# A change to a kernel

A Trainium2 kernel in Tile. Each change is traced through the code before it is run; then its result is given, and at the end why.

## The inputs

From the reference program:

~~~python
D_MODEL = 1024
BATCH = 1
SEQ = 1024
DEPTH = 1
DEC_BATCH = 8
DEC_SEQ = 8
PAST_LEN = 1024
PAGE_SIZE = 128
N_META = 16
ATTN_HEADS = 4
HEAD_DIM = 64
V_DIM = 2 * HEAD_DIM
ATTN_WIDTH = ATTN_HEADS * V_DIM
CONV_WIDTH = D_MODEL - ATTN_WIDTH
QK_COLS = ATTN_HEADS * 2 * HEAD_DIM
IN_COLS = 2 * QK_COLS + ATTN_WIDTH + 3 * CONV_WIDTH
CONV_K = 3
D_FF = 2816
Q_BLOCK = 128
RMS_EPS = 1e-6
SUBLN_EPS = 1e-5
NEG_INF = -1e30
kernel_name = "hymba_diffattn_shortconv_macaron_step"
_drawn_inputs = setup_inputs
def setup_inputs(seed: int = 0) -> dict:
    key = jax.random.key(seed)
    ks = jax.random.split(key, 32)
    n_pages = PAST_LEN // PAGE_SIZE
    n_used = DEC_BATCH * n_pages
    n_pool = n_used + n_used // 4
    f32 = jnp.float32
    def nrm(k, shape, scale):
        return jax.random.normal(k, shape, f32) * scale
    def gain(k):
        return 1.0 + nrm(k, (DEPTH, D_MODEL), 0.05)
    page_table = jax.random.permutation(ks[0], n_pool)[:n_used].reshape(DEC_BATCH, n_pages).astype(jnp.int32)
    return {
        "x_prompt": nrm(ks[1], (BATCH, SEQ, D_MODEL), 1.0),
        "x_sample": nrm(ks[2], (DEC_BATCH, DEC_SEQ, D_MODEL), 1.0),
        "cache_k": nrm(ks[3], (DEPTH, n_pool, PAGE_SIZE, ATTN_HEADS, 2, HEAD_DIM), 1.0),
        "cache_v": nrm(ks[4], (DEPTH, n_pool, PAGE_SIZE, ATTN_HEADS, V_DIM), 1.0),
        "state_conv": nrm(ks[5], (DEPTH, DEC_BATCH, CONV_K - 1, CONV_WIDTH), 1.0),
        "page_table": page_table,
        "meta_tokens": nrm(ks[6], (N_META, D_MODEL), 1.0),
        "ffn1_pre_g": gain(ks[7]),
        "ffn1_w_gate": nrm(ks[8], (DEPTH, D_MODEL, D_FF), D_MODEL ** -0.5),
        "ffn1_w_up": nrm(ks[9], (DEPTH, D_MODEL, D_FF), D_MODEL ** -0.5),
        "ffn1_w_down": nrm(ks[10], (DEPTH, D_FF, D_MODEL), D_FF ** -0.5),
        "ffn1_post_g": gain(ks[11]),
        "mix_pre_g": gain(ks[12]),
        "w_in": nrm(ks[13], (DEPTH, D_MODEL, IN_COLS), D_MODEL ** -0.5),
        "lambda_q1": nrm(ks[14], (DEPTH, HEAD_DIM), 0.1),
        "lambda_k1": nrm(ks[15], (DEPTH, HEAD_DIM), 0.1),
        "lambda_q2": nrm(ks[16], (DEPTH, HEAD_DIM), 0.1),
        "lambda_k2": nrm(ks[17], (DEPTH, HEAD_DIM), 0.1),
        "subln_g": 1.0 + nrm(ks[18], (DEPTH, V_DIM), 0.05),
        "conv_w": nrm(ks[19], (DEPTH, CONV_K, CONV_WIDTH), CONV_K ** -0.5),
        "w_out": nrm(ks[20], (DEPTH, D_MODEL, D_MODEL), D_MODEL ** -0.5),
        "mix_post_g": gain(ks[21]),
        "ffn2_pre_g": gain(ks[22]),
        "ffn2_w_gate": nrm(ks[23], (DEPTH, D_MODEL, D_FF), D_MODEL ** -0.5),
        "ffn2_w_up": nrm(ks[24], (DEPTH, D_MODEL, D_FF), D_MODEL ** -0.5),
        "ffn2_w_down": nrm(ks[25], (DEPTH, D_FF, D_MODEL), D_FF ** -0.5),
        "ffn2_post_g": gain(ks[26]),
    }
def setup_inputs(seed=0):
    import zlib
    import numpy as np
    out = dict(_drawn_inputs(seed))
    spreads = {}
    factors = {'lambda_q1': 8.0, 'subln_g': 2.692, 'ffn2_post_g': 3.556}
    for name, (base, spread) in spreads.items():
        noise = np.random.default_rng([zlib.crc32(name.encode()), seed]).standard_normal(out[name].shape)
        drawn = base * np.exp(spread * noise) if base else spread * noise
        out[name] = __import__('jax').numpy.asarray(drawn.astype(out[name].dtype))
    for name, factor in factors.items():
        out[name] = (out[name] * factor).astype(out[name].dtype)
    return out
~~~

## The kernel

This version passes the check below. Parts that the changes do not touch are left out, as marked.

~~~python
import math
from contextlib import ExitStack, nullcontext
import concourse.bass as bass
import concourse.tile as tile
from concourse import mybir
from concourse._compat import with_exitstack
F32 = mybir.dt.float32
F32R = mybir.dt.float32r
I32 = mybir.dt.int32
AF = mybir.ActivationFunctionType
ALU = mybir.AluOpType
AX = mybir.AxisListType
P = 128
D = 1024
C = D // P
N_META, SEQ = 16, 1024
TP = N_META + SEQ
DB, DT = 8, 8
TS = DB * DT
T = TP + TS
G = 276
HT = 2 * G
# ... lines 23 to 29 stand in the diff
NQ = 512
PAIRS = [(0, 1), (4, 5), (2, 3), (6, 7), (8, 9), (10, 11),
         (16, 20), (17, 21), (12, 13), (18, 22), (19, 23), (14, 15)]
K_ID, K_MASK, K_MNEW, K_E, K_SEL, K_SGN = 0, 128, 640, 960, 1024, 1088
K_W = 1090
@with_exitstack
def hybrid_step(ctx: ExitStack, tc: tile.TileContext, ins, outs, n_pool):
    nc = tc.nc
    pool = lambda name, bufs, space=None: ctx.enter_context(
        tc.tile_pool(name=name, bufs=bufs, **({"space": space} if space else {})))
# ... lines 40 to 42 left out
    dram = pool("dram", 1, bass.MemoryType.DRAM)
    sync, act, dve, gp = nc.sync, nc.scalar, nc.vector, nc.gpsimd
    uid = [0]
    def nm(s):
        uid[0] += 1
        return f"{s}_{uid[0]}"
    f32 = lambda ap: ap.bitcast(F32)
    def enter_psum(**banks):
        entered = []
        for tag, n in banks.items():
            guard = tc.tile_pool(name=f"ps_{tag}", bufs=1, space=bass.MemoryType.PSUM, reuse_waits="tile")
            entered.append((tag, n, guard, guard.__enter__()))
        return [g for _, _, g, _ in entered], {tag: (p, n) for tag, n, _, p in entered}
# ... lines 56 to 58 left out
    FFN_BANKS = {"mm": 6, "st": 2}
    MIX_BANKS = {"qk": 3, "fl": 1, "po": 2, "sa": 2}
    ps_guard, psum = enter_psum(**FFN_BANKS)
    def bank(tag):
        p, n = psum[tag]
        return p.tile([P, 512], F32, tag=tag, name=nm(tag), bufs=n)
    W = mem.tile([P, 7168], F32R, name="W")
    WR = mem.tile([P, 2560], F32, name="WR")
    wset = W.rearrange("p (j h n) -> p j h n", j=7, h=2)
    wraw = WR[:, :2048].rearrange("p (q n) -> p q n", q=4)
    lay = {}
    def enter_layout():
        guard = tc.tile_pool(name="layout", bufs=1, reuse_waits="tile")
        m = guard.__enter__()
        X = [m.tile([P, 15456], F32R, tag=f"X{p}", name=nm("X")) for p in range(2)]
        Y = [m.tile([P, C * HT], F32, tag=f"Y{p}", name=nm("Y")) for p in range(2)]
        lay.update(guard=guard, pool=m, X=X, Y=Y,
                   x14=[x.rearrange("p (j k t) -> p j k t", j=14, k=4) for x in X],
                   xs=[x.rearrange("p (s h t) -> p s h t", s=14, h=2) for x in X],
# ... lines 78 to 87 stand in the diff
    gp.memset(onesD, 1.0 / D)
    misc = const.tile([P, 13], F32, name="misc")
    pt = const.tile([1, DB * NPG], I32, name="pt")
    G_F1PRE, G_F1POST, G_MPRE, G_MPOST, G_F2PRE, G_F2POST = range(6)
    eps_r = const.tile([P, 1], F32, name="eps_r")
    dve.memset(eps_r, RMS_EPS)
# ... lines 94 to 96 left out
    lr = const.tile([P, 2], F32, name="lr")
    sgn = const.tile([P, 1], F32, name="sgn")
    ls = const.tile([P, 2], F32, name="ls")
    def other_constants():
        sync.dma_start(misc, ins["misc"])
        sync.dma_start(pt, ins["page_table"])
# ... lines 103 to 108 stand in the diff
    hid = [[dram.tile([P, HT], F32, name=f"hid{f}_{p}") for p in range(2)] for f in range(NF)]
    q_spill = [dram.tile([P, T], F32, name=f"q_spill{h}") for h in range(H)]
    k_spill = [dram.tile([P, T], F32, name=f"k_spill{h}") for h in range(H)]
    v_spill = dram.tile([H, P, 9, DV], F32, name="v_spill")
    o_spill = [dram.tile([P, T], F32, name=f"o_spill{k}") for k in range(H)]
    c_spill = [dram.tile([P, T], F32, name=f"c_spill{k}") for k in range(4)]
    last_pe, last_dma = [None], [None]
    def dma(dst, src):
        got = sync.dma_start(dst, src)
        last_dma[0] = got.ins
        return got
    def in_turn(f, *args):
        if last_pe[0] is None:
            return f(*args)
        with tc.issue_after(last_pe[0]):
            return f(*args)
    def three(ps, lh, ll, rh, rl, first, last, **kw):
        nc.tensor.matmul(ps, lh, rh, start=first, stop=False, **kw)
        nc.tensor.matmul(ps, lh, rl, start=False, stop=False, **kw)
        last_pe[0] = nc.tensor.matmul(ps, ll, rh, start=False, stop=last, **kw).ins
    def halves(hi, lo, raw, on):
        act.activation(hi, raw, AF.Copy)
        on.tensor_tensor(lo, raw, f32(hi), op=ALU.subtract)
    def temp(tag, n=G, bufs=1):
        return lay["pool"].tile([P, n], F32, tag=tag, name=nm(tag), bufs=bufs)
    def small_tile(tag, shape, bufs=3):
        return small.tile(shape, F32, tag=tag, name=nm(tag), bufs=bufs)
    tables = [None]
    def log_exp():
        if tables[0] == "log_exp":
            return nullcontext()
        tables[0] = "log_exp"
        load = act.preload_act_table_set("natural_log_exp_and_others")
        return tc.issue_after(tc.keep_in_program_order(load).ins)
    def rsqrt(r, ss_ps, q, eps_t, eps):
        with log_exp():
            act.activation(q, ss_ps, AF.Ln, bias=eps_t)
        act.activation(r, q, AF.Exp, scale=-0.5)
        act.activation(q, r, AF.Square, scale=0.5 ** 0.5)
        dve.scalar_tensor_tensor(q, ss_ps, eps, q, op0=ALU.add, op1=ALU.mult)
        dve.scalar_tensor_tensor(r, q, 1.5, r, op0=ALU.subtract, op1=ALU.mult, reverse0=True)
    def mean_r(r, ss):
        for g in range(2):
# ... lines 152 to 205 stand in the diff
        a11, a12, a22, a21 = [wraw[:, q, :] for q in range(4)]
        a3 = WR[:, 2048:2560]
        if n == 0:
            dve.tensor_tensor(a3, a11, a21, op=ALU.add)
        elif n == 1:
            dve.tensor_tensor(a21, a21, a22, op=ALU.add)
        elif n == 2:
            dve.tensor_tensor(a11, a11, a21, op=ALU.add)
        elif n == 5:
            dve.tensor_tensor(a12, a12, a11, op=ALU.add)
        halves(wset[:, n, 0, :], wset[:, n, 1, :], (a11, a21, a11, a12, a3, a12, a22)[n], dve)
    STEPS = [("a", J_P1), ("b", J_Q5), ("a", J_Q6), ("c", J_P2), ("a", J_Q7), ("b", J_P3), ("a", J_Q4)]
    def product(ps, p, j, first):
        x14 = lay["x14"][p]
        for k in range(4):
# ... lines 221 to 231 stand in the diff
            weights_of(src(order[0]))
# ... lines 233 to 241 stand in the diff
                tag, j = STEPS[n]
                first = tag not in banks
                if first:
                    banks[tag] = bank("mm")[:, :G]
                in_turn(product, banks[tag], p, j, first)
                use(n, banks[tag])
            def last(step=step, change=change):
                step(6)
                if change:
                    weights_piece(6)
                    order.pop(0)
                    if order:
                        weights_of(src(order[0]))
            for n in range(6):
                step(n)
                if n == 0 and pending:
# ... lines 258 to 270 stand in the diff
                t = temp(("n1", "n5", "u")[n], bufs=2 if n == 0 else 1)
                act.activation(t, ps, AF.Copy)
                setattr(self, ("n1", "n5", "u")[n], t)
            elif n == 3:
                dve.tensor_tensor(self.n1, ps, self.n1, op=ALU.add)
                self.c11(self.n1)
            elif n == 4:
                dve.scalar_tensor_tensor(self.n5, ps, -1.0, self.n5, op0=ALU.mult, op1=ALU.subtract)
                self.c22(self.n5)
            elif n == 5:
                dve.tensor_tensor(self.u, ps, self.u, op=ALU.add)
                self.c12(self.u)
            else:
                self.c21(ps)
        def c11(self, t):
            pass
        c12 = c22 = c11
    def times_r(t, p, g, on):
        on.tensor_tensor(t, t, lay["R"][p][:, g * G:g * G + G], op=ALU.mult)
# ... lines 290 to 324 stand in the diff
            for i in range(n):
                s = slice(i * 256 + dd * P, i * 256 + dd * P + P)
                t = slice(g * G, g * G + G)
# ... lines 328 to 341 stand in the diff
            todo = [(p, i, f) for p in range(2) for i, f in enumerate(blocks[b + 1])]
            w = wt.pop(n)
            for p in range(2):
                for dd in range(2):
                    for g in range(2):
                        ps = in_turn(sums, p, w, dd, g, b)
                        y = yv[p][:, 2 * q + dd, g * G:g * G + G]
                        if b == 0:
                            act.activation(y, ps, AF.Copy)
                        else:
                            dve.tensor_tensor(y, y, ps, op=ALU.add)
                m = max(2 * q + p - 2, 0), max(2 * q + p - 1, 0)
# ... lines 354 to 459 stand in the diff
            dma(ident, ins["consts"][:, K_ID:K_ID + P])
        v = Y[1][:, 1152 * (h % 2):][:, :1152].rearrange("p (j e) -> p j e", j=9)
        for j0, j1, n in ((0, 4, P), (4, 8, P), (8, 9, 80)):
            ps = bank("st")
            for j in range(j0, j1):
                nc.tensor.transpose(ps[:n, (j - j0) * P:(j - j0 + 1) * P], x[:, j * P:j * P + n], ident)
            act.activation(v[:n, j0:j1, :], ps[:n, :(j1 - j0) * P].rearrange("p (j e) -> p j e", j=j1 - j0), AF.Copy)
        dma(v_spill[h, :, 0:8, :], v[:, 0:8, :])
        dma(v_spill[h, :80, 8, :], v[:80, 8, :])
    cu = Y[0][:, 0:1106]
    cy = [Y[0][:, 1106 + 1104 * n:][:, :1104] for n in range(2)]
    cs = [Y[0][:, 3314 + 80 * n:][:, :80].rearrange("p (b q) -> p b q", b=DB) for n in range(2)]
    rr = [Y[1][:, HT * p:HT * p + HT] for p in range(2)]
    co = [Y[1][:, 2208 + HT * n:][:, :HT] for n in range(4)]
    def conv_ready(j):
        taps = [misc[:, j * 3 + t:j * 3 + t + 1] for t in range(3)]
        y, us = cy[j % 2], cs[j % 2]
        dve.tensor_scalar(y[:, :TP], cu[:, 0:TP], taps[0], None, op0=ALU.mult)
        for t in (1, 2):
            dve.scalar_tensor_tensor(y[:, :TP], cu[:, t:TP + t], taps[t], y[:, :TP], op0=ALU.mult, op1=ALU.add)
        dma(us[:, :, 0:2], ins["state"][j])
        v3 = lambda ap: ap.rearrange("p (b q) -> p b q", b=DB)
        gp.tensor_copy(us[:, :, 2:10], v3(cu[:, 2 + TP:2 + T]))
        yy = v3(y[:, TP:T])
        dve.tensor_scalar(yy, us[:, :, 0:8], taps[0], None, op0=ALU.mult)
        for t in (1, 2):
            dve.scalar_tensor_tensor(yy, us[:, :, t:t + 8], taps[t], yy, op0=ALU.mult, op1=ALU.add)
        for p in range(2):
            gp.tensor_tensor(y[:, p * HT:p * HT + HT], y[:, p * HT:p * HT + HT], lay["R"][p], op=ALU.mult)
        dma(outs["conv_p"][j], cu[:, TP:TP + 2])
        dma(outs["conv_s"][j], us[:, :, 8:10])
    class Product(Parts):
        def __init__(self, j, p):
            self.j, self.p = j, p
        def into(self, g):
            return cu[:, 2 + self.p * HT + g * G:][:, :G]
        def c12(self, t):
            if (self.j, self.p) == (0, 0):
                gp.memset(cu[:, 0:2], 0.0)
                for i in range(2):
                    gp.tensor_tensor(rr[i], lay["R"][i], lay["R"][i], op=ALU.mult)
            dve.tensor_tensor(t, t, self.n5, op=ALU.mult)
            gp.tensor_tensor(self.into(1), t, rr[self.p][:, G:], op=ALU.mult)
        def c21(self, ps):
            dve.scalar_tensor_tensor(self.n1, ps, -1.0, self.n1, op0=ALU.mult, op1=ALU.mult)
            gp.tensor_tensor(self.into(0), self.n1, rr[self.p][:, :G], op=ALU.mult)
            if self.p == 1:
                conv_ready(self.j)
    class Gated(Parts):
        def __init__(self, j, p):
            self.j, self.p = j, p
            self.o = [co[2 * p], co[2 * p + 1]]
        def put(self, n, g, t):
            y = cy[n][:, self.p * HT + g * G:][:, :G]
            gp.tensor_tensor(self.o[n][:, g * G:g * G + G], t, y, op=ALU.mult)
        def c11(self, t):
            self.put(0, 0, t)
        def c22(self, t):
            self.put(1, 1, t)
        def c12(self, t):
            self.put(0, 1, t)
        def c21(self, ps):
            dve.scalar_tensor_tensor(self.o[1][:, :G], ps, -1.0, cy[1][:, self.p * HT:][:, :G], op0=ALU.mult, op1=ALU.mult)
            for n in range(2):
                dma(c_spill[self.j + n][:, self.p * HT:self.p * HT + HT], self.o[n])
    def mixer_unit(u, p):
# ... lines 526 to 532 stand in the diff
    mix_guard = tc.tile_pool(name="mix", bufs=1, reuse_waits="tile")
    mix = mix_guard.__enter__()
    def ring(name, n, w, dt=F32):
        return [mix.tile([P, w], dt, tag=f"{name}{x}", name=nm(name)) for x in range(n)]
    kpages, vpages = ring("kp", 8, 512), ring("vp", 8, 512)
# ... lines 538 to 543 left out
    ks = ring("ks", 1, 320)[0].rearrange("p (h k) -> p h k", h=H)
# ... lines 545 to 554 left out
    gp.memset(onesV, 1.0 / DV)
# ... lines 556 to 560 left out
    dma(cst, ins["consts"])
    def load_qk(h):
        ql, kl, qh, kh = Q[h % 2]
        for lo, hi, src in ((ql, qh, q_spill[h]), (kl, kh, k_spill[h])):
            dma(f32(lo), src[:, :TP])
            halves(hi, lo, f32(lo), dve)
    def load_v(h):
        dma(vbuf[h % 2][:, 0:8, :], v_spill[h, :, 0:8, :])
        dma(vbuf[h % 2][:N_META, 8, :], v_spill[h, :N_META, 8, :])
    load_qk(0)
    load_v(0)
    def mixer_constants():
        lamv, lt = of(tq, "t").rearrange("p (n d) -> p n d", n=4), of(tq, "t")[:, :128].rearrange("p (n d) -> p n d", n=2)
        dma(lamv, ins["lams"].to_broadcast([P, 4, DH]))
        dve.tensor_tensor(lt, lamv[:, 0::2, :], lamv[:, 1::2, :], op=ALU.mult)
        dve.tensor_reduce(ls, lt, op=ALU.add, axis=AX.X)
        act.activation(ls, ls, AF.Exp)
        dve.memset(lr[:, 0:1], 1.0)
        dve.scalar_tensor_tensor(lr[:, 1:2], ls[:, 1:2], -LAMBDA_INIT, ls[:, 0:1], op0=ALU.add, op1=ALU.subtract)
        dve.scalar_tensor_tensor(sgn, cst[:, K_SGN + 1:K_SGN + 2], lr[:, 1:2], cst[:, K_SGN:K_SGN + 1],
                                 op0=ALU.mult, op1=ALU.add)
    mixer_constants()
    def sample_inputs():
        gp.memset(qs_t, 0.0)
        for h in range(H):
            t = of(tq, "t")[:, :TS]
            dma(t, q_spill[h][:, TP:T])
            for m in range(2):
                r = slice(m * DH, (m + 1) * DH)
# ... lines 590 to 594 left out
    def sub_norm(po, ps, n, dst):
        sq, r, q, o = [of(tq, "t")[:, :n] for _ in range(4)]
        act.activation(sq, po, AF.Square)
        nc.tensor.matmul(ps, onesV, sq, start=True, stop=True)
# ... lines 599 to 601 left out
    def prompt_jobs(h):
# ... lines 603 to 605 left out
        def scores(qi):
            rows = N_META if qi == 0 else P
# ... lines 608 to 633 left out
        def weights(got):
            rows, nk, npc, p, mx = got
# ... lines 636 to 647 left out
        def flip(aw, qi):
            rows = N_META if qi == 0 else P
# ... lines 650 to 741 left out
    def sample_gather(pair):
        ps = bank("sa")
        for h in range(H):
            last_pe[0] = nc.tensor.matmul(ps[:, h * 16:h * 16 + 16], s_ob[:, h * DV:(h + 1) * DV],
                                          cst[:, K_SEL + 16 * h:K_SEL + 16 * h + 16], start=True, stop=True).ins
# ... lines 747 to 755 left out
    def stage(kind, *at):
        in_turn({"s": sample_scores, "w": sample_weights, "v": sample_values, "g": sample_gather}[kind], *at)
# ... lines 758 to 762 left out
    for p_ in range(last_pair):
        turns += [("v", p_, 0), ("g", p_ - 1) if p_ else None, ("s", p_ + 1, 0), ("v", p_, 1), None, ("s", p_ + 1, 1),
                  ("w", p_ + 1)]
    turns += [("v", last_pair, 0), ("g", last_pair - 1), ("v", last_pair, 1), ("g", last_pair)]
    turns = [t for t in turns if t]
    jobs = [job for h in range(H) for job in prompt_jobs(h)]
# ... lines 769 to 773 left out
    for step, job in enumerate(jobs):
        if step % 9 == 4 and step // 9 + 1 < H:
            load_qk(step // 9 + 1)
            load_v(step // 9 + 1)
        running = advance(running, [job])
        while turns and (n_turns - len(turns)) * 32 < (step - 1) * n_turns:
            stage(*turns.pop(0))
    while running:
# ... lines 782 to 784 left out
    sps = bank("sa")
    sq, r, q, o = [of(tq, "t")[:, :256] for _ in range(4)]
    act.activation(sq, o_t, AF.Square)
    nc.tensor.matmul(sps[:, :256], onesV, sq, start=True, stop=True)
    rsqrt(r, sps[:, :256], q, eps_s, SUBLN_EPS)
    dve.scalar_tensor_tensor(o, o_t, sub_g, r, op0=ALU.mult, op1=ALU.mult)
    for h in range(H):
        dma(o_spill[h][:, TP:T], o[:, h * TS:h * TS + TS])
    leave(ps_guard)
    mix_guard.__exit__(None, None, None)
    ps_guard, psum = enter_psum(**FFN_BANKS)
# ... lines 796 to 806 stand in the diff
    import concourse.bacc as bacc
    nc = bacc.Bacc("TRN2", target_bir_lowering=False, num_devices=1)
    ins = {k: nc.dram_tensor(f"in_{k}", v.shape, mybir.dt.from_np(v.dtype), kind="ExternalInput").ap()
           for k, v in arrays.items()}
    shapes = {"k_t": (H, P, T), "v_t": (H, P, T), "conv_p": (4, P, 2), "conv_s": (4, P, DB, 2)}
    shapes |= {f"y{i}": (P, C, HT) for i in range(2)}
    outs = {k: nc.dram_tensor(f"out_{k}", s, F32, kind="ExternalOutput").ap() for k, s in shapes.items()}
    with tile.TileContext(nc, schedule_with_timeline_sim=True) as tc:
        hybrid_step(tc, ins, outs, n_pool)
    return nc
def _lay_out(np, i):
    f = np.float32
    g = lambda a: np.ascontiguousarray(a)
    x = np.concatenate([i["meta_tokens"], i["x_prompt"][0], i["x_sample"].reshape(TS, D)], 0)
    xt = x.T.reshape(C, P, T).transpose(1, 0, 2)
    a = {f"x{n}": g(xt[:, :, n * HT:(n + 1) * HT]) for n in range(2)}
    cols = lambda w: w.reshape(C, P, -1, P).transpose(2, 1, 0, 3).reshape(-1, P, 1024)
    quarters = lambda u, v: np.stack([u[..., :NQ], u[..., NQ:], v[..., NQ:], v[..., :NQ]], -2)
    rows = lambda w: g(w.reshape(-1, P, 4, 256).transpose(2, 1, 0, 3).reshape(4, P, -1))
# ... lines 826 to 837 stand in the diff
                                  i["subln_g"][0].reshape(P, 1)], 1))
    a["lams"] = g(np.stack([i[f"lambda_{k}"][0] for k in ("q1", "k1", "q2", "k2")])[None])
    a["page_table"] = g(i["page_table"].reshape(1, DB * NPG))
    n_pool = i["cache_k"].shape[1]
    a["cache_k"] = g(i["cache_k"][0].reshape(n_pool, PAGE, H, P).transpose(0, 3, 2, 1).reshape(n_pool, P, 512))
    a["cache_v"] = g(i["cache_v"][0].reshape(n_pool, PAGE, 512))
    a["state"] = g(i["state_conv"][0].reshape(DB, 2, 4, P).transpose(2, 3, 0, 1))
    c = np.zeros((P, K_W), f)
    r = np.arange(P)
    c[:, K_ID:K_ID + P] = np.eye(P)
    neg = f(-8e30)
    c[:, K_MASK + 384:K_MASK + 512] = np.where(r[None, :] <= r[:, None], 0, neg)
    q = r % 8
    odd = r % 32 // 16
    t = np.arange(80) - 16
    for pair in range(DB // 2):
        ok = (t[None, :] // 8 == (2 * pair + odd)[:, None]) & (t[None, :] >= 0) & (t[None, :] % 8 <= q[:, None])
        c[:, K_MNEW + pair * 80:K_MNEW + pair * 80 + 80] = np.where(ok, 0, neg)
    c[:, K_E:K_E + 64] = (odd * 32 + r // 32 * 8 + q)[:, None] == np.arange(64)[None, :]
    e = np.arange(16)[None, :]
# ... lines 858 to 863 left out
def kernel(**inputs):
    import numpy as np
    from concourse.bass_utils import run_bass_kernel_spmd
    arrays, n_pool = _lay_out(np, {k: np.asarray(v) for k, v in inputs.items()})
    nc = _launch(arrays, n_pool)
    r = run_bass_kernel_spmd(nc, [{f"in_{k}": v for k, v in arrays.items()}], core_ids=[0]).results[0]
    g = lambda k: r[f"out_{k}"]
    y = np.concatenate([g(f"y{n}") for n in range(2)], 2).transpose(2, 1, 0).reshape(T, D)
    kt = g("k_t").transpose(2, 0, 1).reshape(T, H, 2, DH)
    v = g("v_t").transpose(2, 0, 1)
    cp = g("conv_p").transpose(2, 0, 1).reshape(2, 512)
    cs = g("conv_s").transpose(2, 3, 0, 1).reshape(DB, 2, 512)
    c = np.ascontiguousarray
    return (c(y[N_META:TP][None]), c(y[TP:].reshape(DB, DT, D)),
            c(kt[:TP][None, None]), c(v[:TP][None, None]), c(cp[None, None]),
            c(kt[TP:].reshape(1, DB, DT, H, 2, DH)), c(v[TP:].reshape(1, DB, DT, H, DV)), c(cs[None]))
~~~

## The check

Each version is built for the chip and then run in the instruction-level simulator with its race detector on. The run must end, and the outputs must be finite and agree with the reference within bounds. A version can fail by a data race, a semaphore race, a deadlock, NaN or inf, wrong values, a read of memory that it has not written, or a refusal by the build. The simulator fills memory that was never written with NaN and refuses most reads of bytes that still belong to an earlier tile. Tile gives a tile its slot at its first write; tiles of one tag take their slots in the order in which the code first writes them, while other ready work may be reordered; a deadlock over slots is found when the kernel is built.

## Change 1, to the kernel above

~~~diff
--- before.py
+++ after.py
@@ -23,7 +23,7 @@
 H, DH, DV = 4, 64, 128
 FF = 2816
 NF = FF // P
-NBIG, NLAST = 6, 4
+NBIG, NFIRST = 6, 4
 PAGE, NPG = 128, 8
 LAMBDA_INIT = 0.8 - 0.6 * math.exp(-0.0)
 RMS_EPS, SUBLN_EPS = 1e-6, 1e-5
@@ -78,10 +78,13 @@
                    yv=[y.rearrange("p (c t) -> p c t", c=C) for y in Y],
                    R=[m.tile([P, HT], F32, tag=f"R{p}", name=nm("R")) for p in range(2)])
     enter_layout()
-    res_of = lambda p: f32(lay["X"][p][:, 6624:11040]).rearrange("p (a g k t) -> p a k g t", a=2, g=2, k=4)
-    def load_res(p, src):
-        for c in PAIR_K:
-            dma(res_of(p)[:, c // 4, c % 4], src[:, c, :].rearrange("p (g t) -> p g t", g=2))
+    RES = [(6, 8), (12, 6)]
+    def res_of(p, c):
+        s0 = (4 * RES[p][c // 4] + c % 4) * G
+        return f32(lay["X"][p][:, s0:s0 + 5 * G]).rearrange("p (s t) -> p s t", t=G)[:, ::4, :]
+    def load_res(p, src, a):
+        for c in range(4 * a, 4 * a + 4):
+            dma(res_of(p, c), src[:, c, :].rearrange("p (g t) -> p g t", g=2))
     gains = const.tile([P, 6, C], F32, name="gains")
     sync.dma_start(gains, ins["gains"])
     onesD = const.tile([P, P], F32, name="onesD")
@@ -103,6 +106,7 @@
         for g in (G_F1POST, G_F2POST):
             dve.tensor_scalar(gains[:, g, :], gains[:, g, :], 0.5, None, op0=ALU.mult)
         dve.tensor_scalar(sub_g, misc[:, 12:13], 1.0 - LAMBDA_INIT, None, op0=ALU.mult)
+    early = {k: dram.tile([P, 2048], F32, name=f"early_{k}") for k in ("w1", "in", "w2")}
     x_in = [dram.tile([P, C, HT], F32, name=f"x_in{i}") for i in range(2)]
     x_spill = [dram.tile([P, C, HT], F32, name=f"x_spill{i}") for i in range(2)]
     x_mid = [dram.tile([P, C, HT], F32, name=f"x_mid{i}") for i in range(2)]
@@ -152,54 +156,88 @@
             s = slice(g * G, g * G + G)
             ps = bank("st")[:, :G]
             nc.tensor.matmul(ps, onesD, ss[:, s], start=True, stop=True)
-            rsqrt(r[:, s], ps, temp("sq", HT)[:, :G], eps_r, RMS_EPS)
+            rsqrt(r[:, s], ps, temp("sq", bufs=2), eps_r, RMS_EPS)
     def sq_add(ss, src, first):
-        if first:
-            act.activation(ss, src, AF.Square)
-        else:
-            sq = temp("sq", HT)
-            act.activation(sq, src, AF.Square)
-            dve.tensor_tensor(ss, ss, sq, op=ALU.add)
+        for g in range(2):
+            s = slice(g * G, g * G + G)
+            if first:
+                act.activation(ss[:, s], src[:, s], AF.Square)
+            else:
+                sq = temp("sq", bufs=2)
+                act.activation(sq, src[:, s], AF.Square)
+                dve.tensor_tensor(ss[:, s], ss[:, s], sq, op=ALU.add)
     J_P1, J_Q5, J_Q6, J_P2, J_Q7, J_P3, J_Q4 = range(7)
     PAIR_K = [0, 4, 1, 5, 2, 6, 3, 7]
-    def quarters_of(p, k, w):
+    def quarters(p):
         x14, yv = lay["x14"][p], lay["yv"][p]
-        ks = slice(k, k + w)
-        quarter = lambda c, g: yv[:, c:c + w, g * G:g * G + G]
-        b11, b12, b21, b22 = quarter(k, 0), quarter(k, 1), quarter(4 + k, 0), quarter(4 + k, 1)
-        if p == 0:
-            t = [temp("n1", bufs=2), temp("n1", bufs=2), temp("n5")]
-            t = [x[:, None, :] for x in t] if w == 1 else t
-        else:
-            t = [lay["Y"][0][:, w * G * i:w * G * i + w * G].rearrange("p (k t) -> p k t", k=w) for i in range(3)]
-        def split(j, raw):
-            halves(x14[:, 7 + j, ks, :], x14[:, j, ks, :], raw, dve)
-        dve.tensor_tensor(t[0], b11, b12, op=ALU.subtract)
-        dve.scalar_tensor_tensor(t[1], t[0], -1.0, b22, op0=ALU.mult, op1=ALU.subtract)
-        split(0, b11)
-        split(1, t[0])
-        yield
-        dve.tensor_tensor(b12, b22, b12, op=ALU.subtract)
-        dve.scalar_tensor_tensor(t[2], t[1], -1.0, b21, op0=ALU.mult, op1=ALU.subtract)
-        split(2, t[1])
-        split(3, b21)
-        yield
-        split(4, b12)
-        split(5, b22)
-        split(6, t[2])
-        yield
-    def prepare(p, ready, g):
+        for k in range(4):
+            b11, b12, b21, b22 = [yv[:, c, g * G:g * G + G] for c in (k, k + 4) for g in range(2)]
+            def split(j, raw):
+                halves(x14[:, 7 + j, k, :], x14[:, j, k, :], raw, dve)
+            t1, t6 = temp("n1", bufs=2), temp("n1", bufs=2)
+            dve.tensor_tensor(t1, b11, b12, op=ALU.subtract)
+            dve.scalar_tensor_tensor(t6, t1, -1.0, b22, op0=ALU.mult, op1=ALU.subtract)
+            split(0, b11)
+            split(1, t1)
+            yield
+            t7, t4 = temp("n5"), temp("n1", bufs=2)
+            dve.tensor_tensor(t7, b22, b12, op=ALU.subtract)
+            dve.scalar_tensor_tensor(t4, t6, -1.0, b21, op0=ALU.mult, op1=ALU.subtract)
+            split(2, t6)
+            split(3, b21)
+            yield
+            split(4, t7)
+            split(5, b22)
+            split(6, t4)
+            yield
+    def heads(p, ready, g):
         ss2 = temp("ss2", HT)
         for n, (c, x) in enumerate(ready):
             sq_add(ss2, x, n == 0)
             act.activation(x, x, AF.Copy, scale=gains[:, g, c:c + 1])
             yield
-            if p == 0 and n % 2:
-                yield from quarters_of(p, n // 2, 1)
-            elif n % 4 == 3:
-                yield from quarters_of(p, n // 4 * 2, 2)
         mean_r(lay["R"][p], ss2)
         yield
+    class Background:
+        def __init__(self, *named):
+            self.named = list(named)
+        def step(self):
+            while self.named:
+                if next(self.named[0][1], self) is not self:
+                    return
+                self.named.pop(0)
+        def need(self, name):
+            while any(n == name for n, _ in self.named):
+                self.step()
+    def in_step(*gens):
+        gens = list(gens)
+        while gens:
+            gens = [g for g in gens if next(g, gens) is not gens]
+            yield
+    def plain(u, p, raw, use, outer, step):
+        def part(cs, gs):
+            for c in cs:
+                for g in gs:
+                    for n in range(2):
+                        q = (0, 3)[n] if c < 4 else (1, 2)[n]
+                        w = raw[:, q * NQ + c % 4 * P:][:, :P]
+                        last_pe[0] = nc.tensor.matmul(banks[n, g], w, lay["yv"][p][:, c, g * G:g * G + G],
+                                                      start=c == PAIR_K[0], stop=c == PAIR_K[-1]).ins
+        banks = {}
+        if outer:
+            banks.update({(n, g): bank("mm")[:, :G] for g in range(2) for n in range(2)})
+            for c in PAIR_K:
+                in_turn(part, [c], range(2))
+                step()
+            for g in range(2):
+                use.plain(g, banks[0, g], banks[1, g])
+        else:
+            for g in range(2):
+                banks.update({(n, g): bank("mm")[:, :G] for n in range(2)})
+                for i in range(0, 8, 2):
+                    in_turn(part, PAIR_K[i:i + 2], [g])
+                    step()
+                use.plain(g, banks[0, g], banks[1, g])
     def weights_of(src):
         dma(wraw, src)
     def weights_piece(n):
@@ -221,11 +259,20 @@
             s = slice(k * P, (k + 1) * P)
             three(ps, wset[:, j, 0, s], wset[:, j, 1, s], x14[:, 7 + j, k, :], x14[:, j, k, :],
                   first and k == 0, k == 3, skip_group_check=True)
-    def seven(jobs, src, uses, background=iter(()), loaded=False):
+    late_raw = f32(W[:, 5120:7168])
+    def phase(n, src, early, late, uses, background, loaded=False):
+        raws = {late: late_raw, 1 - late: WR[:, :2048]}
         if not loaded:
-            weights_of(src(jobs[0][0]))
-            for n in range(7):
-                weights_piece(n)
+            weights_of(src(1 - late))
+        dma(late_raw, early)
+        for u, p in [(0, 0), (1, 0), (0, 1)] if late == 0 else [(0, 0), (0, 1), (1, 0)]:
+            background.need(("h", p))
+            plain(u, p, raws[u], uses(u, p), u == 0, background.step)
+        seven([(2, 0), (2, 1), (1, 1)] + [(u, p) for u in range(3, n) for p in range(2)], src, uses, background)
+    def seven(jobs, src, uses, background):
+        weights_of(src(jobs[0][0]))
+        for n in range(7):
+            weights_piece(n)
         order = [u for i, (u, _) in enumerate(jobs) if i == 0 or jobs[i - 1][0] != u]
         order.pop(0)
         if order:
@@ -233,9 +280,7 @@
         pending = None
         for i, (u, p) in enumerate(jobs):
             change = i + 1 < len(jobs) and jobs[i + 1][0] != u
-            if p:
-                for _ in background:
-                    pass
+            background.need(("x", p))
             use = uses(u, p)
             banks = {}
             def step(n, p=p, use=use, banks=banks):
@@ -258,13 +303,9 @@
                     pending()
                 if change:
                     weights_piece(n)
-                for _ in range(BG):
-                    next(background, None)
+                background.step()
             pending = last
         pending()
-        for _ in background:
-            pass
-    BG = 1
     class Parts:
         def __call__(self, n, ps):
             if n in (0, 1, 2):
@@ -290,35 +331,39 @@
     class Hidden(Parts):
         def __init__(self, f, p):
             self.f, self.p = f, p
-            n = 4 + (2 * f + p) % 4
-            self.h = lay["yv"][0][:, n, :]
         def gated(self, t, g):
             times_r(t, self.p, g, dve)
             act.activation(t, t, AF.Silu)
             tables[0] = "silu"
             times_r(t, self.p, g, gp)
+        def put(self, t, g):
+            dma(hid[self.f][self.p][:, g * G:g * G + G], t)
         def c11(self, t):
             self.gated(t, 0)
         def c12(self, t):
             self.gated(t, 1)
-            dve.tensor_tensor(self.h[:, G:], t, self.n5, op=ALU.mult)
+            dve.tensor_tensor(t, t, self.n5, op=ALU.mult)
+            self.put(t, 1)
         def c21(self, ps):
-            dve.scalar_tensor_tensor(self.h[:, :G], ps, -1.0, self.n1, op0=ALU.mult, op1=ALU.mult)
-            dma(hid[self.f][self.p], self.h)
+            dve.scalar_tensor_tensor(self.n1, ps, -1.0, self.n1, op0=ALU.mult, op1=ALU.mult)
+            self.put(self.n1, 0)
+        def plain(self, g, gate, up):
+            t = temp("u")
+            dve.tensor_tensor(t, gate, lay["R"][self.p][:, g * G:g * G + G], op=ALU.mult)
+            act.activation(t, t, AF.Silu)
+            tables[0] = "silu"
+            times_r(t, self.p, g, gp)
+            dve.tensor_tensor(t, t, up, op=ALU.mult)
+            self.put(t, g)
     def load_inputs(slot, src, on):
         dma(f32(slot[:, 0, :]), src)
         halves(slot[:, 1, :], slot[:, 0, :], f32(slot[:, 0, :]), on)
-    def down(src, where, blocks, w_main, w_last, places_main, g_post, g_pre, res, dst):
-        main, last_fs = blocks[:-1], blocks[-1]
+    def down(src, where, blocks, w_src, place, g_post, g_pre, res, dst):
         X, xs, yv, R = lay["X"], lay["xs"], lay["yv"], lay["R"]
+        nb = len(blocks) - 1
         def slot(b, p, i):
             t, s0 = where(b, p)
             return xs[t][:, s0 + i]
-        def unit(view, raw, wsrc, n):
-            lo, hi, raw = view[:, :n], view[:, n:2 * n], raw[:, :n]
-            dma(raw, wsrc)
-            halves(hi, lo, raw, dve)
-            return lo, hi
         def sums(p, w, dd, g, b):
             ps = bank("mm")[:, :G]
             n = len(blocks[b])
@@ -328,14 +373,22 @@
                 x = slot(b, p, i)
                 three(ps, w[1][:, s], w[0][:, s], x[:, 1, t], x[:, 0, t], i == 0, i == n - 1)
             return ps
-        items = [(b, q) for b in range(len(main)) for q in range(4)]
+        items = [(b, q) for b in range(nb) for q in range(4)]
         wt = {}
         def load_item(n):
-            if n < len(items):
-                b, q = items[n]
-                wt[n] = unit(places_main(n), WR[:, :1536], w_main(b, q), 256 * len(main[b]))
+            b, q = items[n] if n < len(items) else (nb, n - len(items))
+            w = 256 * len(blocks[b])
+            raw = WR[:, n % 2 * 1024:][:, :w] if w <= 1024 else WR[:, :w]
+            if b == nb and q >= 2:
+                view = X[1][:, 6624 + 3072 * (q - 2):]
+            else:
+                view = place(n)
+            lo, hi = view[:, :w], view[:, w:2 * w]
+            dma(raw, w_src(b, q))
+            halves(hi, lo, raw, dve)
+            wt[n] = lo, hi
         for p in range(2):
-            for i, f in enumerate(main[0]):
+            for i, f in enumerate(blocks[0]):
                 load_inputs(slot(0, p, i), src(f, p), gp if i % 3 == 2 else dve)
             load_item(p)
         for n, (b, q) in enumerate(items):
@@ -354,106 +407,112 @@
                 for p_, i, f in todo[m[0] * len(todo) // 6:m[1] * len(todo) // 6]:
                     load_inputs(slot(b + 1, p_, i), src(f, p_), gp if i % 2 else dve)
             load_item(n + 2)
-            if b == len(main) - 1 and q < 2:
-                wt[f"l{q}"] = unit(X[1][:, (4416, 13248)[q]:][:, :2048], WR[:, 1536:], w_last(q), 1024)
-        for q in (2, 3):
-            wt[f"l{q}"] = unit(X[1][:, 6624 + 2048 * (q - 2):][:, :2048], WR[:, 1536:], w_last(q), 1024)
+        ni = len(items)
+        load_item(ni + 2)
+        load_item(ni + 3)
+        def ready(p):
+            mean_r(R[p], R[p])
+            for c in PAIR_K:
+                x = yv[p][:, c, :]
+                x3 = x.rearrange("p (g t) -> p g t", g=2)
+                dve.scalar_tensor_tensor(x, x, gains[:, g_post, c:c + 1], R[p], op0=ALU.mult, op1=ALU.mult)
+                dve.tensor_tensor(x3, x3, res_of(p, c), op=ALU.add)
+                dma(dst[p][:, c, :], x)
+                yield c, x
         def junction(p):
-            xr, r = res_of(p), R[p]
-            mean_r(r, r)
-            yield
-            def ready():
-                for c in PAIR_K:
-                    x = yv[p][:, c, :]
-                    dve.scalar_tensor_tensor(x, x, gains[:, g_post, c:c + 1], r, op0=ALU.mult, op1=ALU.mult)
-                    x3 = x.rearrange("p (g t) -> p g t", g=2)
-                    dve.tensor_tensor(x3, x3, xr[:, c // 4, c % 4], op=ALU.add)
-                    dma(dst[p][:, c, :], x)
-                    yield c, x
             if g_pre is None:
-                yield from (None for _ in ready())
-            else:
-                yield from prepare(p, ready(), g_pre)
-        load_res(0, res[0])
-        first = None
-        nb = len(blocks) - 1
+                return [(("h", p), (None for _ in ready(p)))]
+            return [(("h", p), heads(p, ready(p), g_pre)), (("x", p), quarters(p))]
+        load_res(0, res[0], 0)
+        load_res(0, res[0], 1)
+        load_res(1, res[1], 0)
+        first = Background()
         for p in range(2):
-            for q in range(4):
+            for q in (0, 1, 2, 3) if p == 0 else (0, 2, 1, 3):
                 for dd in range(2):
                     d = 2 * q + dd
                     for g in range(2):
-                        ps = in_turn(sums, p, wt[f"l{q}"], dd, g, nb)
+                        ps = in_turn(sums, p, wt[ni + q], dd, g, nb)
                         y = yv[p][:, d, g * G:g * G + G]
                         dve.tensor_tensor(y, y, ps, op=ALU.add)
-                        if first:
-                            for _ in range(2):
-                                next(first, None)
+                        for _ in range(2):
+                            first.step()
                     sq_add(R[p], yv[p][:, d, :], d == 0)
+                if p and q == 2:
+                    load_res(1, res[1], 1)
             if p == 0:
-                first = junction(0)
-            else:
-                load_res(1, res[1])
-        for _ in first:
-            pass
-        return junction(1)
+                first = Background(*junction(0))
+        while first.named:
+            first.step()
+        return Background(*junction(1))
     def ffn_down(w, res, dst, g_post, g_pre):
-        blocks = [range(0, 6), range(6, 12), range(12, 18), range(18, 22)]
-        places = lambda n: lay["X"][0][:, 3072 * n:3072 * n + 3072] if n < 2 else W[:, n % 2 * 3072:][:, :3072]
-        return down(lambda f, p: hid[f][p], lambda b, p: (p, (6, 0, 6, 0)[b]), blocks, lambda b, q: ins[f"{w}_dnm"][b, q],
-                    lambda q: ins[f"{w}_dnl"][q], places, g_post, g_pre, res, dst)
-    def first_jobs(n):
-        return [(0, 0), (1, 0), (1, 1), (0, 1)] + [(u, p) for u in range(2, n) for p in range(2)]
+        blocks = [range(0, 4), range(4, 10), range(10, 16), range(16, 22)]
+        place = lambda n: lay["X"][0][:, 2528 + 2048 * n:] if n < 2 else W[:, n % 2 * 3072:]
+        return down(lambda f, p: hid[f][p], lambda b, p: (p, (6, 0, 6, 0)[b]), blocks,
+                    lambda b, q: ins[f"{w}_dnm"][b - 1, q] if b else ins[f"{w}_dnf"][q], place, g_post, g_pre, res, dst)
     def entering(p):
         for c in PAIR_K:
             yield c, lay["yv"][p][:, c, :]
-    for c in PAIR_K:
+    dma(lay["yv"][0][:, 0, :], ins["x0"][:, 0, :])
+    weights_of(ins["w1_gu"][0])
+    for c in PAIR_K[1:]:
         dma(lay["yv"][0][:, c, :], ins["x0"][:, c, :])
-    weights_of(ins["w1_gu"][0])
-    for n in range(7):
-        weights_piece(n)
+    dma(early["w1"], ins["w1_gu"][1])
     for c in PAIR_K:
         dma(lay["yv"][1][:, c, :], ins["x1"][:, c, :])
-    for _ in prepare(0, entering(0), G_F1PRE):
-        pass
+    background = Background((("h", 0), heads(0, entering(0), G_F1PRE)),
+                            (("h", 1), in_step(heads(1, entering(1), G_F1PRE), quarters(0))),
+                            (("x", 0), iter(())), (("x", 1), quarters(1)))
+    background.need(("h", 0))
     other_constants()
-    for p_ in range(2):
-        dma(x_in[p_], ins[f"x{p_}"])
-    seven(first_jobs(NF), lambda f: ins["w1_gu"][f], Hidden, prepare(1, entering(1), G_F1PRE), loaded=True)
+    for p in range(2):
+        dma(x_in[p], ins[f"x{p}"])
+    phase(NF, lambda f: ins["w1_gu"][f], early["w1"], 1, Hidden, background, loaded=True)
+    dma(early["in"], ins["w_in"][0])
+    dma(early["w2"], ins["w2_gu"][0])
     background = ffn_down("w1", x_in, x_spill, G_F1POST, G_MPRE)
     Y = lay["Y"]
     ov = [Y[0][:, 1104 * n:1104 * n + 1104] for n in range(4)]
     class Unit2(Parts):
         def __init__(self, u, p):
             self.units, self.p = PAIRS[u], p
+            if u >= 4:
+                self.rows = [ov[2 * (u % 2) + n] for n in range(2)]
+        def put(self, n, g, src, on, scale=None):
+            u, s = self.units[n], slice(g * G, g * G + G)
+            t = slice(self.p * HT + g * G, self.p * HT + g * G + G)
+            r = lay["R"][self.p][:, s]
+            if u >= 8:
+                to = self.rows[n][:, t]
+            elif scale or on is None:
+                to = temp("n1", bufs=2) if scale else temp("u")
+            else:
+                to = src
+            if scale:
+                dve.scalar_tensor_tensor(to, src, scale, r, op0=ALU.mult, op1=ALU.mult)
+            else:
+                (on or dve).tensor_tensor(to, src, r, op=ALU.mult)
             if u < 4:
-                self.o = [Y[0][:, HT * (4 - 4 * p + 2 * (u % 2) + n):][:, :HT] for n in range(2)]
-            else:
-                self.o = [ov[2 * (u % 2) + n][:, p * HT:p * HT + HT] for n in range(2)]
-                self.rows = [ov[2 * (u % 2) + n] for n in range(2)]
-        def put(self, n, g, t):
-            s = slice(g * G, g * G + G)
-            gp.tensor_tensor(self.o[n][:, s], t, lay["R"][self.p][:, s], op=ALU.mult)
+                dma(q_spill[u][:, t], to)
+            elif u < 8:
+                dma(outs["k_t"][u - 4][:, t], to)
+                dma(k_spill[u - 4][:, t], to)
         def c11(self, t):
-            self.put(0, 0, t)
+            self.put(0, 0, t, gp)
         def c22(self, t):
-            self.put(1, 1, t)
+            self.put(1, 1, t, gp)
         def c12(self, t):
-            self.put(0, 1, t)
+            self.put(0, 1, t, gp)
         def c21(self, ps):
-            dve.scalar_tensor_tensor(self.o[1][:, :G], ps, -1.0, lay["R"][self.p][:, :G], op0=ALU.mult, op1=ALU.mult)
-            for n, u in enumerate(self.units):
-                store(u, self.p, self.o[n])
-                if u >= 8 and self.p:
-                    store_values(u - 8, self.rows[n])
-    def store(u, p, x):
-        h, s = u % 4, slice(p * HT, p * HT + HT)
-        if u < 4:
-            dma(q_spill[h][:, s], x)
-        elif u < 8:
-            dma(outs["k_t"][h][:, s], x)
-            dma(k_spill[h][:, s], x)
-        else:
-            dma(outs["v_t"][h][:, s], x)
+            self.put(1, 0, ps, dve, -1.0)
+            if self.units[0] >= 8:
+                for n, u in enumerate(self.units):
+                    dma(outs["v_t"][u - 8][:, self.p * HT:self.p * HT + HT], self.rows[n][:, self.p * HT:self.p * HT + HT])
+                    if self.p:
+                        store_values(u - 8, self.rows[n])
+        def plain(self, g, *both):
+            for n, ps in enumerate(both):
+                self.put(n, g, ps, None)
     def store_values(h, x):
         ident = Y[1][:, 2304:2304 + P]
         if h == 0:
@@ -526,7 +585,7 @@
         if u < 6:
             return Unit2(u, p)
         return Gated(2 * (u // 9), p) if u in (8, 11) else Product({6: 0, 7: 1, 9: 2, 10: 3}[u], p)
-    seven(first_jobs(12), lambda u: ins["w_in"][u], mixer_unit, background)
+    phase(12, lambda u: ins["w_in"][u], early["in"], 0, mixer_unit, background)
     leave(ps_guard)
     lay["guard"].__exit__(None, None, None)
     ps_guard, psum = enter_psum(**MIX_BANKS)
@@ -796,11 +855,11 @@
     enter_layout()
     last_pe[0] = None
     both = lambda k, p: (o_spill[k] if k < 4 else c_spill[k - 4])[:, p * HT:p * HT + HT]
-    background = down(both, lambda b, p: (p, 0) if b else (0, 6 + 4 * p), [range(4, 8), range(0, 4)], lambda b, q: ins["w_out"][1, q],
-                      lambda q: ins["w_out"][0, q], lambda n: W[:, n % 3 * 2048:][:, :2048], G_MPOST, G_F2PRE, x_spill, x_mid)
-    seven(first_jobs(NF), lambda f: ins["w2_gu"][f], Hidden, background)
-    for _ in ffn_down("w2", x_mid, [outs["y0"], outs["y1"]], G_F2POST, None):
-        pass
+    background = down(both, lambda b, p: (p, 0) if b else (0, 6 + 2 * p), [range(4, 6), [6, 7, 0, 1, 2, 3]],
+                      lambda b, q: ins["w_out_l"][q] if b else ins["w_out_f"][q], lambda n: W[:, n % 2 * 3072:],
+                      G_MPOST, G_F2PRE, x_spill, x_mid)
+    phase(NF, lambda f: ins["w2_gu"][f], early["w2"], 0, Hidden, background)
+    ffn_down("w2", x_mid, [outs["y0"], outs["y1"]], G_F2POST, None).need(("h", 1))
     lay["guard"].__exit__(None, None, None)
     leave(ps_guard)
 def _launch(arrays, n_pool):
@@ -826,12 +885,13 @@
     for n, s in (("w1", "ffn1"), ("w2", "ffn2")):
         a[f"{n}_gu"] = g(quarters(cols(i[f"{s}_w_gate"][0]), cols(i[f"{s}_w_up"][0])))
         w = i[f"{s}_w_down"][0]
-        a[f"{n}_dnm"] = g(np.stack([rows(w[b * NBIG * P:(b + 1) * NBIG * P]) for b in range(3)]))
-        a[f"{n}_dnl"] = rows(w[3 * NBIG * P:])
+        a[f"{n}_dnf"] = rows(w[:NFIRST * P])
+        a[f"{n}_dnm"] = g(np.stack([rows(w[(NFIRST + b * NBIG) * P:][:NBIG * P]) for b in range(3)]))
     w = cols(i["w_in"][0])
     a["w_in"] = g(quarters(w[[u for u, _ in PAIRS]], w[[v for _, v in PAIRS]]))
     w = i["w_out"][0]
-    a["w_out"] = g(np.stack([rows(w[:512]), rows(w[512:])]))
+    a["w_out_f"] = rows(w[512:768])
+    a["w_out_l"] = rows(np.concatenate([w[768:], w[:512]], 0))
     a["gains"] = g(np.stack([i[k][0].reshape(C, P).T for k in
                              ("ffn1_pre_g", "ffn1_post_g", "mix_pre_g", "mix_post_g", "ffn2_pre_g", "ffn2_post_g")], 1))
     a["misc"] = g(np.concatenate([i["conv_w"][0].reshape(3, 4, P).transpose(2, 1, 0).reshape(P, 12),
~~~

### Trace

1. Hunks in order.
 - `NLAST` becomes `NFIRST` = 4.
 - `res_of(p, c)` and `load_res(p, src, a)`: residual columns of X.
 - `early`: three DRAM tiles [128, 2048].
 - `mean_r`, `sq_add`: tag `sq` goes from 1×552 to 2×276 columns.
 - `quarters`, `heads`, `Background`, `in_step`, `plain`: tags n1, n5, ss2; banks mm and st.
 - `phase`, `late_raw`: W columns 5120–7168. `seven` loses `loaded` and its draining loops.
 - `Hidden`: stages in temps rather than Y[0]; gains `plain`.
 - `down`, `ffn_down`: block sizes 4,6,6,6; weight places in W and X.
 - Entry code, `Unit2`, both later callers, and the `_lay_out` arrays `dnf`, `dnm`, `w_out_f`, `w_out_l`.

2. Residual indices. An X slot is 1104 columns, 14 of them. For p=0, RES (6, 8) with `[:, ::4, :]` of five G-blocks gives slots 6,7 and 8,9: 6624–11040. For p=1, (12, 6) gives 13248–15456 and 6624–8832. The largest end is (48+3+5)·276 = 15456, the tile width. In bounds, and each chunk yields [128, 2, 276], matching the rearranged source.

3. Do the FFN weights overwrite inputs still in use? Block 0 sits in slots 6–9. Items 0 and 1 sit in X[0] 2528–4576 and 4576–6624, ending where slot 6 begins. Block 1 loads begin after q=1, p=0: two of twelve entries, X[0] slots 0,1, columns 0–2208, below 2528. Slots 2,3 follow q=1, p=1, when both items have been read. Middle items use W 0–3072 and 3072–6144. Last items: n=12,13 in W, n=14,15 in X[1] 6624–9696 and 9696–12768, while block 3 sits in slots 0–5. Residual half a=0 of p=1 starts at 13248, clear. Half a=1 overlaps n=14 and is loaded under `if p and q == 2:` in the order (0, 2, 1, 3), so after its last reader; Tile orders the overlap.

4. Output projection. Block 0 is chunks 4,5, X[0] slots 6,7 (p=0) and 8,9 (p=1). Block 1 `[6, 7, 0, 1, 2, 3]` matches `np.concatenate([w[768:], w[:512]], 0)`, and `w[512:768]` matches block 0. Widths are 512 and 1536; the raw slices fit 2560. The FFN slices w[:512] and then 768 rows at 512, 1280, 2048 cover 2816.

5. `plain` arithmetic. The quarters are u low, u high, v high, v low; `(0, 3)[n] if c < 4 else (1, 2)[n]` picks u for n=0 and v for n=1. Start is c=0, stop c=7, the ends of `PAIR_K`. Each group has its own bank: four at once when outer, of six; first writes run (0,g0),(1,g0),(0,g1),(1,g1), as allocated. The non-outer call takes the two left, then two freed by `use.plain`. `Hidden.plain` forms silu(gate·r)·r·up, the same product as `gated`.

6. Are all jobs covered? `phase` does (0,0), (1,0), (0,1); `seven` begins (2,0), (2,1), (1,1), then u≥3. Unit 1 is reloaded through `order`, which becomes [1, 3, ...]. The pending `last` of (2,1) makes piece 6 and loads unit 3 before `weights_piece(0)` of (1,1). In order.

7. `late_raw` covers wset j=5,6. The DMA into it follows the final block's reads of W up to 6144 in code, and `weights_piece(5)` follows the plain reads; Tile tracks both. Who writes `early`? w1 before phase one, in and w2 before the first `ffn_down`. With late=1, raws are {1: late, 0: WR}, and `weights_of(ins["w1_gu"][0])` filled WR. With late=0, early holds unit 0 and `weights_of(src(1))` fills WR. Consistent.

8. Shapes of the early copies: `early` is [128, 2048], while `ins["w1_gu"][1]` is [128, 4, 512] from the stack on axis -2. Element counts and row-major order agree, so the bytes would be right. Does the builder want equal shapes in a DMA? The printed transfers elsewhere match shapes. The Trainium skill does not forbid it, and its DMA page reports DRAM-to-DRAM copies whose sides split dims differently. This remains open as a build risk, not a shown fault.

9. Slot deadlock over n1 and n5: could `quarters(1)` straddle Parts jobs, whose n1 lives past the next job's step 0? Count the steps. Phase one: `need(("h", 1))` drains the 13 rounds of `in_step` and advances quarters(1) once; (0,1) and (1,0) give 16 more, against 12 yields. Phases with late=0: 9 yields of heads and 12 of quarters against 24 steps. So quarters(1) ends before `seven` starts. Within one k, t4 takes t1's slot after split(1), and the next t6 takes t4's after split(6): each release lies earlier in the code. `plain` uses only tag u.

10. In `down`, p=1 gives 16 × 2 = 32 steps against 21 for junction(0), and the while loop drains any rest. Does quarters(0) overwrite residuals unread? It comes after heads(0), which has consumed every `res_of(0, c)`. Quarters no longer writes Y, so `plain` reads intact yv.

11. `quarters` signs: t1 = b11−b12, t6 = −t1−b22, t7 = b22−b12, t4 = −t6−b21, identical to the removed forms, in the same split positions.

12. `Unit2.put`: c11, c22, c12, c21 map to (0,0), (1,1), (0,1), (1,0) with −1 on the last, as before. Pairs 0–3 hold q and k units and go to DRAM by halves; pairs 4,5 define `rows`. The extra n1 in c21 reuses the job's own n1, finished after step 3. The GpSimd operands are SBUF temps and R; PSUM sources go to `dve`. The PSUM page bars GpSimd from PSUM, and no call breaks that.

13. Storage: `sq` totals the same 552 columns; nothing else grows in SBUF. `rsqrt` gets a [128, 276] q, which fits its operands.

14. Weighing. No race, stale read or slot cycle was found. The riskiest new access is the raw weights in W columns 5120–7168, closed by the plains standing before `seven` rewrites j=5,6. The open point is step 8, a possible build refusal. The forecast is a pass.

Verdict before the run: it passes the check (chance of passing: 70 in 100).

### Result

The version passed the check. It also gave the right result on a Trainium2 chip.

## Why change 1 passed

A near version produced NaN or inf:

~~~text
NonfiniteError: x_in1_101 has 70656 nan elements, 100%
~~~

From that version to this one:

~~~diff
--- before.py
+++ after.py
@@ -448,5 +448,5 @@
     def ffn_down(w, res, dst, g_post, g_pre):
         blocks = [range(0, 4), range(4, 10), range(10, 16), range(16, 22)]
-        place = lambda n: lay["X"][0][:, 2048 * n:] if n < 2 else W[:, n % 2 * 3072:]
+        place = lambda n: lay["X"][0][:, 2528 + 2048 * n:] if n < 2 else W[:, n % 2 * 3072:]
         return down(lambda f, p: hid[f][p], lambda b, p: (p, (6, 0, 6, 0)[b]), blocks,
                     lambda b, q: ins[f"{w}_dnm"][b - 1, q] if b else ins[f"{w}_dnf"][q], place, g_post, g_pre, res, dst)
@@ -466,4 +466,6 @@
     background.need(("h", 0))
     other_constants()
+    for p in range(2):
+        dma(x_in[p], ins[f"x{p}"])
     phase(NF, lambda f: ins["w1_gu"][f], early["w1"], 1, Hidden, background, loaded=True)
     dma(early["in"], ins["w_in"][0])
~~~

The first projection takes its residuals from DRAM: `load_res` copies `src[:, c, :]`, with `res` being `x_in`. The risk is that nothing has filled `x_in`. The line that prevents it is `dma(x_in[p], ins[f"x{p}"])`, placed before `phase`; the earlier kernel had the same fill with `p_`.

The near version lacks that loop, and its message is `x_in1_101 has 70656 nan elements, 100%`. That is 128 × 552, one chunk `src[:, c, :]`, in a DRAM tile never written. The rule is the check's own: unwritten memory holds NaN. That `x_in1` is named before `x_in0` likely follows from readiness: `load_res(1, res[1], 0)` fills X[1] from column 13248, clear of the inputs, while p=0's residuals wait for slots 6–9 of X[0].

The other differing line hides a second fault, not shown by the run. With `2048 * n`, item 1 occupies X[0] columns 2048–4096. Slots 0 and 1, columns 0–2208, are loaded after q=1, p=0, so 160 columns of item 1's weights change before p=1 reads them. Tile orders these accesses as written, so the sums would likely be wrong. `2528 + 2048 * n` puts item 1 at 4576–6624, past slots 0–3.

The trace in hindsight. The forecast was right. Step 3 decided the weight places and its counts hold; no step asked who fills `x_in`, the fault the near version died of.

Step 9, "drains the 13 rounds", is false: `need(("h", 0))` already advances one round and the eight steps of (0,0) eight more, leaving four. Its conclusion stands.

Step 12, "reuses the job's own n1", is not fixed by the code: the next job's n1 is written first, and a later extra n1 can take the slot of an earlier extra. Its "SBUF temps and R" leaves out `self.rows`, the rows of Y[0] that `gp` writes for pairs 4 and 5; these are SBUF too, so no GpSimd operand is in PSUM.

The result settles step 8: the build accepts the [128, 4, 512] source into [128, 2048].

To carry over. When residuals are read from a DRAM tile, find the copy that fills it before the first read. When weights share a tile with inputs loaded between the two halves' sums, check which columns the second half still reads.
